# A change to a kernel

A Trainium2 kernel in Tile. Each change is traced through the code before it is run; then its result is given, and at the end why.

## The inputs

From the reference program:

~~~python
D_MODEL = 2048
BATCH = 1
SEQ = 512
DEPTH = 1
DEC_BATCH = 8
DEC_SEQ = 8
PAST_LEN = 512
PAGE_SIZE = 128
N_HEADS = 8
N_KV_HEADS = 2
HEAD_DIM = 128
GROUP = N_HEADS // N_KV_HEADS
D_ATTN = N_HEADS * HEAD_DIM
D_KV = N_KV_HEADS * HEAD_DIM
IDX_HEADS = 8
IDX_DIM = 64
TOPK_MAX = 256
Q_BLOCK = 128
N_BUCKETS = 32
MAX_DISTANCE = 128
D_CONV = D_MODEL // 2
CONV_WIDTH = 31
EPS = 1e-6
NEG = -1e30
SPLITS = (('q', D_ATTN), ('k', D_KV), ('v', D_KV), ('z_attn', D_ATTN),
          ('q_idx', IDX_HEADS * IDX_DIM), ('k_idx', IDX_DIM), ('w_idx', IDX_HEADS),
          ('glu_val', D_CONV), ('glu_gate', D_CONV), ('z_conv', D_CONV),
          ('gate_attn', D_MODEL), ('gate_conv', D_MODEL))
D_IN = sum(w for _, w in SPLITS)
kernel_name = 'dsa_conformer_gated_hybrid_step'
_first_inputs = setup_inputs
_narrow_inputs = setup_inputs
~~~

The reference program's inputs, by name, type and shape:

~~~text
x_prompt: float32 [1, 512, 2048]
x_sample: float32 [8, 8, 2048]
cache_k: float32 [1, 40, 128, 2, 128]
cache_v: float32 [1, 40, 128, 2, 128]
cache_kidx: float32 [1, 40, 128, 64]
state_conv: float32 [1, 8, 30, 1024]
page_table: int32 [8, 4]
ln_g: float32 [1, 2048]
w_in: float32 [1, 2048, 10312]
conv_w: float32 [1, 31, 1024]
conv_b: float32 [1, 1024]
conv_norm_g: float32 [1, 1024]
conv_norm_b: float32 [1, 1024]
w_pw: float32 [1, 1024, 1024]
b_pw: float32 [1, 1024]
w_up_attn: float32 [1, 1024, 2048]
w_up_conv: float32 [1, 1024, 2048]
w_out: float32 [1, 2048, 2048]
rel_bias: float32 [32, 8]
final_g: float32 [2048]
~~~

## The kernel

This version passes the check below. Parts that the changes do not touch are left out, as marked.

~~~python
import math
from contextlib import ExitStack, contextmanager, nullcontext
import numpy as np
import concourse.bass as bass
import concourse.tile as tile
from concourse import mybir
F32 = mybir.dt.float32
R = mybir.dt.float32r
BF = mybir.dt.bfloat16
I32 = mybir.dt.int32
AF = mybir.ActivationFunctionType
OP = mybir.AluOpType
AX = mybir.AxisListType
PSUM = bass.MemoryType.PSUM
DRAM = bass.MemoryType.DRAM
D = 2048
SEQ = 512
NB = 8
TS = 8
T = SEQ + NB * TS
HS = (slice(0, 256), slice(256, T))
T2 = T // 2
TS2 = (slice(0, T2), slice(T2, T))
HN = (256, T - 256)
NH = 8
PAST = 512
D_IN = 10312
C_Q, C_K, C_V, C_Z, C_QI, C_KI = 0, 1024, 1280, 1536, 2560, 3072
C_GV, C_GG, C_ZC, C_GA, C_GC = 3144, 4168, 5192, 6216, 8264
CW = 31
EPS = 1e-6
FMAX = float(np.finfo(np.float32).max)
LOW = -3.0e38
NEG = -1e30
BL = 648
NWARM = 20
NZ = 6
CO = {}
def _consts():
    n = 0
    parts = []
    def add(name, a):
        nonlocal n
        f = np.zeros((128, a.shape[1]), np.float32)
        f[: a.shape[0]] = a
        CO[name] = (n, n + a.shape[1])
        n += a.shape[1]
        parts.append(f)
    add("ident", np.eye(128))
    r = np.arange(128)
# ... lines 51 to 70 left out
    add("bucket", (np.arange(32)[:, None] == bucket[None, :]).astype(np.float32))
    return np.concatenate(parts, 1)
CONSTS = _consts()
def build(tc, I, O):
    nc = tc.nc
    v, s, g, pe = nc.vector, nc.scalar, nc.gpsimd, nc.tensor
    dma = nc.sync.dma_start
# ... lines 78 to 80 left out
    def pri(level):
        old = tc.cur_priority
        start = level * 1000000 + count.get(level, 0)
        tc.cur_priority = start
        yield
        count[level] = count.get(level, 0) + tc.cur_priority - start
        tc.cur_priority = old
    def ap(h, off, dims):
        return bass.AP(tensor=h.tensor, offset=h.offset + off, ap=[list(d) for d in dims])
    per = ctx.enter_context(tc.tile_pool(name="per", bufs=1))
    ps = ctx.enter_context(tc.tile_pool(name="ps", bufs=1, space=PSUM))
    dr = ctx.enter_context(tc.tile_pool(name="dr", bufs=1, space=DRAM))
    def pw(name="pw"):
        return ps.tile([128, 512], F32, name=name, tag="w", bufs=3)
    def po(name="po"):
        return ps.tile([128, 512], F32, name=name, tag="o", bufs=1)
    def st(name="st"):
        return per.tile([128, T], F32, name=name, tag="st", bufs=3)
    zs_d = dr.tile([NH, 128, T], F32, name="zs_d")
    q_d = dr.tile([NH, 128, T], F32, name="q_d")
    dw_d = dr.tile([8, 128, T], F32, name="dw_d")
    s_d = dr.tile([8, 128, T], F32, name="s_d")
    a_d = dr.tile([NH, 128, T], F32, name="a_d")
    zc_d = dr.tile([8, 128, T], F32, name="zc_d")
    ga_d = dr.tile([16, 128, T], F32, name="ga_d")
    gc_d = dr.tile([16, 128, T], F32, name="gc_d")
    row_d = dr.tile([8, BL], F32, name="row_d")
    bias_d = dr.tile([8, 128 * BL], F32, name="bias_d")
    ncc = CONSTS.shape[1]
    cst = per.tile([128, CO["expand"][0]], F32, name="cst")
    def C(name, p=128):
        a, b = CO[name]
        return cst[:p, a:b]
    ident = C("ident")
    more = []
    def raw_tile():
        if more and turn[0] % 2:
            t = more[0].tile([128, 8, 128], F32, name="wx", tag="wx", bufs=2)
        else:
            t = per.tile([128, 8, 128], F32, name="wraw", tag="wraw", bufs=2)
        turn[0] += 1
        return t
    turn = [0]
    def weight_unit(w, width, c0, n, kt0, lvl=0):
        with pri(lvl) if lvl is not None else nullcontext():
            raw = raw_tile()
            dma(raw[:, :, :n], ap(w, kt0 * 128 * width + c0, [[width, 128], [128 * width, 8], [1, n]]))
            return split(raw, n)
    def split(raw, n=128):
        k = raw.shape[1]
        hi = per.tile([128, 8, 128], R, name="whi", tag="whi", bufs=3)[:, :k, :n]
        s.copy(hi, raw[:, :, :n])
        lo = per.tile([128, 8, 128], R, name="wlo", tag="wlo", bufs=3)[:, :k, :n]
        v.tensor_sub(lo, raw[:, :, :n], hi.bitcast(F32))
        return hi, lo
    def strassen(pool, w, width, ca, cb, A, ev, kts=16, lvl=6, EV=1):
        n = kts // 2
        with pri(0):
            raws = []
            for c0, half, tag in ((ca, 0, "wraw"), (cb, 0, "wraw"), (ca, 1, "wx"), (cb, 1, "wx")):
                t = (per.tile([128, 8, 128], F32, name="wraw", tag="wraw", bufs=2) if tag == "wraw" else
                     pool.tile([128, 8, 128], F32, name="wx", tag="wx", bufs=2))[:, :n]
                dma(t, ap(w, half * n * 128 * width + c0, [[width, 128], [128 * width, n], [1, 128]]))
                raws.append(t)
            b11, b12, b21, b22 = raws
            t1 = pool.tile([128, 8, 128], F32, name="t1", tag="wt", bufs=2)[:, :n]
            t2 = pool.tile([128, 8, 128], F32, name="t2", tag="wt", bufs=2)[:, :n]
        def product(raw, x):
            p = ps.tile([128, 512], F32, name="mms", tag="mm", bufs=4)[:, :T2]
            with pri(0):
                hi, lo = split(raw)
            with pri(lvl):
                for k in range(n):
                    for j, (a, part) in enumerate(((hi, 0), (hi, 1), (lo, 0))):
                        pe.matmul(p, a[:, k], A[x](part, k), start=(k == 0 and j == 0), stop=(k == n - 1 and j == 2))
            return p
        def kept():
            return pool.tile([128, T2], F32, name="sk", tag="sk", bufs=5)
        k1, k5, u2, v2 = (kept() for _ in range(4))
        def add(out, a, b):
            with pri(EV):
                v.tensor_add(out, a, b)
        p = product(b11, "A11")
        with pri(EV):
            s.copy(k1, p)
        with pri(0):
            v.tensor_sub(t1, b12, b11)
        p = product(t1, "S1")
        with pri(EV):
            s.copy(k5, p)
        with pri(0):
            v.tensor_sub(t2, b22, t1)
        p = product(t2, "S2")
        add(u2, p, k1)
        p = product(b22, "S4")
        with pri(0):
            v.tensor_sub(b22, b22, b12)
        add(v2, u2, k5)
        add(v2, p, v2)
        with pri(EV):
            ev(0, 1, v2)
        p = product(b21, "A12")
        with pri(0):
            v.tensor_sub(b21, b21, t2)
        add(k1, p, k1)
        with pri(EV):
            ev(0, 0, k1)
        p = product(b22, "S3")
        add(u2, p, u2)
        add(k5, u2, k5)
        with pri(EV):
            ev(1, 1, k5)
        p = product(b21, "A22")
        add(u2, p, u2)
        with pri(EV):
            ev(1, 0, u2)
    def block(w, width, c0, x, n=128, kts=16, lvl=6, hs=(0, 1), units=None):
        p = {h: ps.tile([128, 512], F32, name=f"mm{h}", tag="mm", bufs=4) for h in hs}
        for u in range(kts // 8):
            hi, lo = units[u] if units else weight_unit(w, width, c0, n, u * 8)
            with pri(lvl):
                for k in range(8):
                    kt = u * 8 + k
                    for j, (a, part) in enumerate(((hi, 0), (hi, 1), (lo, 0))):
                        for h in hs:
                            pe.matmul(p[h][:n, :HN[h]], a[:, k, :n], x(part, kt, h),
                                      start=(kt == 0 and j == 0), stop=(kt == kts - 1 and j == 2))
        return p
    def halves(p):
        return [(p[h][:, :HN[h]], HS[h]) for h in range(2)]
    def rsqrt(pool, var, shape, tag, tiles=None, last=True):
        if tiles:
            r, t = tiles
        else:
            r = pool.tile(shape, F32, name="rs_r", tag=tag + "r", bufs=2)
            t = pool.tile(shape, F32, name="rs_t", tag=tag + "t", bufs=2)
# ... lines 217 to 221 left out
        if not last:
            return r, t
        v.tensor_mul(r, r, t)
        return r
    X = [per.tile([128, 2, 8, T], R, name=f"x{i}", tag=f"x{i}") for i in range(2)]
    xk = lambda part, kt: X[kt // 8][:, part, kt % 8]
    cp = per.tile([128, 8, 36], F32, name="cp")
    idx = per.tile([128, 8], I32, name="idx")
    TILES = [(i * 128, 128) for i in range(4)] + [(512, 64)]
    def xrows(i):
        return (ap(I["x_prompt"], i * 128 * D, [[D, 128], [1, D]]) if i < 4
                else ap(I["x_sample"], 0, [[D, 64], [1, D]]))
    with tc.tile_pool(name="p0", bufs=1) as p0, pri(-1):
        one = p0.tile([128, 1], F32, name="one")
        v.memset(one, 1.0)
        s.activation(one, one, AF.Sqrt)
        ptr = p0.tile([128, 32], I32, name="ptr")
        ptf = p0.tile([128, 8], F32, name="ptf")
        xt = [p0.tile([128, D], F32, name=f"xt{i}") for i in range(5)]
        ss = p0.tile([128, 5, 3], F32, name="ss")
        g.memset(ss, 0.0)
        glin = p0.tile([16, 128], F32, name="glin")
        gcol = p0.tile([128, 16], F32, name="gcol")
        def load(i):
            for cs in (slice(0, D // 2), slice(D // 2, D)):
                dma(xt[i][:TILES[i][1], cs], xrows(i)[:, cs])
        wz = p0.tile([128, 512], BF, name="wz")
        v.memset(wz, 0.0)
        pz = ps.tile([128, 512], F32, name="pz", tag="o", bufs=1)
        for _ in range(NWARM):
# ... lines 252 to 256 left out
        dma(ptr, ap(I["page_table"], 0, [[0, 128], [1, 32]]))
        units = [weight_unit(I["w_in"], D_IN, C_KI, 72, u, lvl=None) for u in (0, 8)]
        for i in (2, 3, 4):
            load(i)
        dma(cst[:, 128:], ap(I["consts"], 128, [[ncc, 128], [1, CO["expand"][0] - 128]]))
        pt = ps.tile([128, 512], F32, name="pt", tag="w", bufs=3)
        pe.transpose(pt[:, :16], glin, ident[:16, :16])
        v.tensor_copy(gcol, pt[:, :16])
        PT_TAGS = (("mm", "w"), ("w", "w", "w", "o"))
        SQ = [[("A", 0, 1024), ("D", 1024, 2048)], [("A", 0, 1024), ("A", 1024, 1536), ("D", 1536, 2048)]] + \
             [[("A", 0, 1024), ("D", 1024, 2048)]] * 2 + [[("A", 0, 1024), ("A", 1024, 1536), ("D", 1536, 2048)]]
        SCALE = [(0, 1, "D"), (1, 3, "P"), (3, 4, "D"), (4, 8, "P"), (8, 12, "P"), (12, 16, "P")]
        junk = p0.tile([128, 2, D // 2], BF, name="junk")
        for h, tiles in enumerate(((0, 1), (2, 3, 4))):
            for i in tiles:
                n = TILES[i][1]
                for k, (eng, c0, c1) in enumerate(SQ[i]):
                    x, out = xt[i][:n, c0:c1], ss[:n, i, k:k + 1]
                    if eng == "A":
                        s.activation(junk[:n, 0, :c1 - c0], x, AF.Square, accum_out=out)
                    else:
                        v.scalar_tensor_tensor(junk[:n, 1, :c1 - c0], x, 1.0, x, op0=OP.mult, op1=OP.mult,
                                               accum_out=out)
            m = len(tiles)
            var, rt, rr = (p0.tile([128, 3], F32, name=nm, tag=nm, bufs=2)[:, :m] for nm in ("var", "rt", "rr"))
            with pri(-2):
                v.tensor_reduce(var, ss[:, tiles[0]:tiles[0] + m], AX.X, OP.add)
                v.tensor_scalar(var, var, 1.0 / D, EPS, op0=OP.mult, op1=OP.add)
                s.activation(rt, var, AF.Sqrt)
# ... lines 286 to 289 left out
                for c0, c1, eng in SCALE:
                    for k, i in enumerate(tiles):
                        x = xt[i][:TILES[i][1], c0 * 128:c1 * 128]
                        n = TILES[i][1]
                        (g if eng == "P" else v).tensor_scalar(x, x, rr[:n, k:k + 1], rt[:n, k:k + 1],
                                                               op0=OP.mult, op1=OP.mult)
            for kt in range(16):
                tag = PT_TAGS[h][kt % len(PT_TAGS[h])]
                pt = ps.tile([128, 512], F32, name="pt", tag=tag, bufs={"mm": 4, "w": 3, "o": 1}[tag])
                for i in tiles:
                    t0, n = TILES[i]
                    pe.transpose(pt[:, t0 - h * 256:t0 - h * 256 + n], xt[i][:n, kt * 128:(kt + 1) * 128],
                                 ident[:n, :n])
                o = xk(0, kt)[:, HS[h]]
                src = pt[:, :HN[h]]
                s.activation(o, src, AF.Copy, scale=gcol[:, kt:kt + 1])
                v.scalar_tensor_tensor(xk(1, kt)[:, HS[h]], src, gcol[:, kt:kt + 1], o.bitcast(F32),
                                       op0=OP.mult, op1=OP.subtract)
        for q in range(4):
# ... lines 309 to 311 left out
        v.tensor_copy(idx, ptf)
    xin = lambda part, kt, h: xk(part, kt)[:, HS[h]]
    win = lambda c0, n=128, lvl=6: block(I["w_in"], D_IN, c0, xin, n, 16, lvl)
    p1c = tc.tile_pool(name="p1", bufs=1)
    p1 = p1c.__enter__()
    pAc = tc.tile_pool(name="pA", bufs=1)
    pA = pAc.__enter__()
    CH, TK, EV = 3, 5, 1
    with pri(CH):
        cs2 = p1.tile([128, 512], F32, name="cs2", tag="L", bufs=2)
        dma(cs2[:64], ap(I["consts"], CO["expand"][0], [[ncc, 64], [1, 512]]))
        expand = p1.tile([64, 512], BF, name="expand")
        v.tensor_copy(expand, cs2[:64])
        hsum = p1.tile([128, 4, 64], F32, name="hsum", tag="PT", bufs=2)
        dma(hsum, ap(I["consts"], CO["hsum"][0], [[ncc, 128], [64, 4], [1, 64]]))
        onehot = p1.tile([32, BL], F32, name="onehot", tag="A")
        dma(onehot, ap(I["consts"], CO["bucket"][0], [[ncc, 32], [1, BL]]))
        rb = p1.tile([32, 8], F32, name="rb")
        dma(rb, I["rel_bias"])
        brow = p1.tile([8, BL], F32, name="brow", tag="ktok")
# ... lines 332 to 337 left out
        bias_s = p1.tile([128, 520], F32, name="bias_s")
        for b2 in range(2):
            dma(bias_s[b2 * 64:(b2 + 1) * 64], ap(bias_d, 7, [[128 * BL, 8], [BL - 1, 8], [1, 520]]))
    def gather(out, cache, width, b):
        src = ap(cache, 0, [[width, 40 * 32], [1, width]])
        return g.indirect_dma_start(out=out, out_offset=None, in_=src,
                                    in_offset=bass.IndirectOffsetOnAxis(ap=idx[:, b:b + 1], axis=0))
    p = block(I["w_in"], D_IN, C_KI, xin, 72, units=units)
    kwQ = p1.tile([128, T + 512], F32, name="kwQ", tag="kcT", bufs=2)
    kwT = kwQ[:72, :T]
    QB = kwQ[:, T:].rearrange("p (j c) -> p j c", j=4)
    kst = p1.tile([128, SEQ], R, name="kst", tag="kcT", bufs=2)
    KN = p1.tile([128, 4, 8], F32, name="KN")
    kwt = p1.tile([128, 5, 72], F32, name="kwt")
    wsc = p1.tile([128, 4, 8], F32, name="wsc")
    wcol = p1.tile([128, 4], F32, name="wcol")
    wsel = p1.tile([128, 4, 64], F32, name="wsel", tag="aTs")
    SC = 0.125 / math.sqrt(8.0)
    with pri(EV):
        for src, sl in halves(p):
            s.copy(kwT[:, sl], src[:72])
    with pri(CH):
        s.copy(kst[:64], kwT[:64, :SEQ])
# ... lines 361 to 373 left out
        wt = p1.tile([128, 4, 8], F32, name="wt", tag="PN")
        v.tensor_tensor(wt, pt[:, :32].rearrange("p (j h) -> p j h", j=4),
                        C("hmask")[:, None, :].to_broadcast([128, 4, 8]), op=OP.mult)
        v.tensor_reduce(wcol, wt, AX.X, OP.add)
        for j in range(4):
            v.tensor_scalar(wsel[:, j, :], hsum[:, j, :], wcol[:, j:j + 1], SC, op0=OP.mult, op1=OP.mult)
        dma(ap(O["kidx_prompt"], 0, [[64, 128], [128 * 64, 4], [1, 64]]), kwt[:, :4, :64])
        dma(ap(O["kidx_sample"], 0, [[64, 64], [1, 64]]), kwt[:64, 4, :64])
    NW, NQ = SEQ - 128, T - 128
    qa = pA.tile([128, 2, 6, NW], R, name="qa")
    qb = p1.tile([128, 2, 2, NW], R, name="qb", tag="A")
    qdup = lambda part, h: qa[:, part, h] if h < 6 else qb[:, part, h - 6]
    qi = p1.tile([128, 4, 64], F32, name="qi", tag="qsm")
    for c in range(4):
        p = ps.tile([128, 512], F32, name="mm1", tag="mm", bufs=4)
        for u in range(2):
            hi, lo = weight_unit(I["w_in"], D_IN, C_QI + 128 * c, 128, u * 8)
            with pri(6):
                for k in range(8):
                    kt = u * 8 + k
                    for j, (a, part) in enumerate(((hi, 0), (hi, 1), (lo, 0))):
                        pe.matmul(p[:, :NQ], a[:, k], xk(part, kt)[:, 128:],
                                  start=(kt == 0 and j == 0), stop=(kt == 15 and j == 2))
        with pri(EV):
            s.copy(qi[:, c], p[:, NW:NQ])
            for e in range(2):
# ... lines 400 to 403 left out
                for o in (slice(0, 64), slice(64, 128)):
                    v.tensor_sub(lo[o], p[rows, :NW], hi[rows].bitcast(F32))
    with pri(CH):
        v.memset(QB, 0.0)
        qs = qi.rearrange("p c (j e t) -> p e j c t", j=4, e=2)
# ... lines 409 to 415 left out
    with pri(CH):
        sc[4] = p1.tile([64, 6 + 520], F32, name="sc4")
        acc = po()
        accn = pw()
        for j in range(4):
            kic = p1.tile([128, 2, 256], F32, name="kic", tag="zt", bufs=2)
            for e in range(2):
                gather(kic[:, e, :], I["cache_kidx"], 256, 2 * j + e)
            kip = p1.tile([128, 4, 2, 64], F32, name="kip", tag="bt", bufs=2)
# ... lines 425 to 428 left out
            kt_ = p1.tile([128, 512], F32, name="kicT", tag="PT", bufs=2)
# ... lines 430 to 432 left out
            rl = p1.tile([128, 520], F32, name="rl", tag="L", bufs=2)
# ... lines 434 to 442 left out
    def scores(i):
        W = 128 * (i + 1)
        t = p1.tile([128, W], F32, name=f"sc{i}")
        sc[i] = t
        with pri(CH):
            for h in range(8):
# ... lines 449 to 452 left out
                rl = p1.tile([128, 520], F32, name="rl", tag="L", bufs=2)
# ... lines 454 to 460 left out
    def select(i, rounds):
        t = sc[i]
        n = t.shape[0]
        with pri(TK):
            for _ in range(rounds):
                m8 = p1.tile([128, 8], F32, name="m8", tag="m8", bufs=2)
                v.max(m8[:n], t)
                v.match_replace(out=t, in_to_replace=m8[:n], in_values=t, imm_value=-FMAX)
# ... lines 469 to 474 left out
    am = p1.tile([64, T], BF, name="am")
    with pri(TK):
        v.tensor_scalar(am[:, :512], sc[4][:, 6:518], -FMAX, NEG, op0=OP.not_equal, op1=OP.mult)
        t8 = p1.tile([64, 8], F32, name="t8")
# ... lines 479 to 482 left out
    kh = p1.tile([128, 2, SEQ], R, name="kh")
    kl = p1.tile([128, 2, SEQ], R, name="kl")
    kTs = p1.tile([128, 2, 64], F32, name="kTs")
    vt = p1.tile([128, 5, 256], F32, name="vt")
    vT = [None, None]
    def tokens(dst, srcs, kv):
        for i, (t0, n) in enumerate(TILES):
            pt = pw()
            pe.transpose(pt[:n, :128], srcs[:, t0:t0 + n], ident)
            s.copy(dst[:n, i, kv * 128:(kv + 1) * 128], pt[:n, :128])
    def put_tokens(op_, os_, src):
        dma(ap(op_, 0, [[256, 128], [128 * 256, 4], [1, 256]]), src[:, :4])
        dma(ap(os_, 0, [[256, 64], [1, 256]]), src[:64, 4])
    ktok = p1.tile([128, 5, 256], F32, name="ktok", tag="ktok")
# ... lines 497 to 519 left out
    pBc = tc.tile_pool(name="pB", bufs=1, side="right")
# ... lines 521 to 528 left out
    qsm = p1.tile([128, 8, 8, 8], F32, name="qsm", tag="qsm")
    with pri(CH):
        qss = p1.tile([128, NH, 64], F32, name="qss", tag="zt", bufs=2)
        dma(qss, ap(q_d, 512, [[T, 128], [128 * T, NH], [1, 64]]))
        v.tensor_copy(qsm.rearrange("p b h t -> p h b t"), qss.rearrange("p h (b t) -> p h b t", b=8))
    def silu_store(c0, dst):
        p = win(c0)
        z = st("z")
        with pri(EV):
            for src, sl in halves(p):
                s.activation(z[:, sl], src, AF.Sigmoid)
            for src, sl in halves(p):
                v.tensor_mul(z[:, sl], z[:, sl], src)
            dma(dst, z)
    def gate_store(c0, dst):
        p = win(c0)
        z = st("gt")
        with pri(EV):
            for src, sl in halves(p):
                s.activation(z[:, sl], src, AF.Sigmoid)
            dma(dst, z)
    with pri(CH):
        cpar = p1.tile([35, 1024], F32, name="cpar", tag="kcT", bufs=2)
# ... lines 552 to 562 left out
    def conv_tile(c, pair=None):
        sg = st("sg")
        u = pB.tile([128, 30 + SEQ + 8 * 38], F32, name="u", tag="u", bufs=2)
# ... lines 566 to 580 left out
        else:
            held = {}
            def ev(i, b, x):
                if b == 1:
                    held[i] = x
                    return
                s.activation(sg[:, TS2[i]], x, AF.Sigmoid)
                if i == 0:
                    v.tensor_mul(up[:, 30:30 + T2], held[0], sg[:, :T2])
                else:
                    v.tensor_mul(up[:, 30 + T2:], held[1][:, :SEQ - T2], sg[:, T2:SEQ])
                    v.tensor_mul(us[:, :, 30:], held[1][:, SEQ - T2:].rearrange("p (b t) -> p b t", b=8),
                                 sg[:, SEQ:].rearrange("p (b t) -> p b t", b=8))
            pair(C_GG + 128 * c, C_GV + 128 * c, ev)
        with pri(CH):
            stt = pB.tile([120, 2, 128], F32, name="stt", tag="stt", bufs=2)
# ... lines 597 to 601 left out
            tail = pB.tile([128, 94], F32, name="tail", tag="tail")
# ... lines 603 to 606 left out
            utok = pB.tile([94, 128], F32, name="utok", tag="utok")
# ... lines 608 to 612 left out
        with pri(TK):
            dw = pB.tile([128, T], F32, name="dw", tag="dw", bufs=2)
# ... lines 615 to 623 left out
            for b in (0, 4):
                x = us[:, b:b + 4, :8]
                x = bass.AP(tensor=x.tensor, offset=x.offset, ap=[list(x.ap[0]), [38, 4], [1, 8], [1, CW]])
                tp = pB.tile([128, 4, 8, CW], F32, name="tp", tag="tp")
# ... lines 628 to 631 left out
    SCALE = 128 ** -0.5
    def softmax(Lt, W, mx):
        nm = p1.tile([128, 1], F32, name="nm", tag="nm", bufs=4)
        v.tensor_scalar(nm, mx, -1.0, None, op0=OP.mult)
        sm = p1.tile([128, 1], F32, name="sm", tag="sm", bufs=4)
        s.activation(Lt[:, :W], Lt[:, :W], AF.Exp, bias=nm, accum_out=sm)
        ri = p1.tile([128, 1], F32, name="ri", tag="ri", bufs=4)
        v.reciprocal(ri, sm)
        return ri
    def prompt_head(h):
        kv = h // 4
        got = {}
        def first(i):
            if i == 0:
                load()
            got[i] = scores_of(i)
        def second(i):
            if i == 0:
                got["out"] = po()
            values_of(i, got[i], got["out"])
            if i == 3:
                zt = got["zt"]
                v.tensor_mul(zt, got["out"], zt)
                dma(a_d[h][:, :512], zt)
        def load():
            bt = p1.tile([128, 512], F32, name="bt", tag="bt", bufs=2)
            dma(bt, ap(bias_d, h * 128 * BL + 135, [[BL - 1, 128], [1, 512]]))
            zt = p1.tile([128, 512], F32, name="zt", tag="zt", bufs=2)
            dma(zt, zs_d[h][:, :512])
            qf_ = p1.tile([128, 512], F32, name="qf", tag="qf", bufs=2)
            dma(qf_, q_d[h][:, :512])
            got.update(bt=bt, zt=zt, qf=qf_)
        def scores_of(i):
            bt, qf_ = got["bt"], got["qf"]
            W = 128 * (i + 1)
            S = pw()
            qf = qf_[:, i * 128:(i + 1) * 128]
            qh = p1.tile([128, 128], R, name="qh", tag="qh", bufs=2)
            ql = p1.tile([128, 128], R, name="ql", tag="ql", bufs=2)
# ... lines 671 to 674 left out
            Lt = p1.tile([128, T], F32, name="Lt", tag="L", bufs=2)
            v.scalar_tensor_tensor(Lt[:, :W], S[:, :W], SCALE, bt[:, 384 - 128 * i:], op0=OP.mult, op1=OP.add)
            mask = C("dmask") if i == 0 else sc[i]
            mx = p1.tile([128, 1], F32, name="mx", tag="mx", bufs=4)
            v.tensor_tensor_reduce(Lt[:, :W], Lt[:, :W], mask, 1.0, LOW, OP.add, OP.max, mx)
            ri = softmax(Lt, W, mx)
            s.activation(Lt[:, :W], Lt[:, :W], AF.Copy, scale=ri)
            return Lt
        def values_of(i, Lt, out):
            W = 128 * (i + 1)
            pt = pw()
            for b in range(i + 1):
                pe.transpose(pt[:, b * 128:(b + 1) * 128], Lt[:, b * 128:(b + 1) * 128], ident)
            PT = p1.tile([128, 512], F32, name="PT", tag="PT", bufs=2)
            s.copy(PT[:, :W], pt[:, :W])
            for b in range(i + 1):
                pe.matmul(out[:, i * 128:(i + 1) * 128], vt[:, b, kv * 128:(kv + 1) * 128],
                          PT[:, b * 128:(b + 1) * 128], start=(b == 0), stop=(b == i))
        return [(lambda i=i: first(i), lambda i=i: second(i)) for i in range(4)]
    aTs = p1.tile([128, NH, 64], F32, name="aTs", tag="aTs")
    def sample_group(G):
        got = {}
        def second():
            sample_values(G, *got["x"])
        def first():
            got["x"] = sample_scores(G)
        return [(first, second)]
    def sample_scores(G):
        vc = p1.tile([128, 2, 1024], F32, name="vc", tag="A")
        kcTs = []
        for b2 in range(2):
            b = 2 * G + b2
            gather(vc[:, b2, :], I["cache_v"], 1024, b)
            kc = p1.tile([128, 4, 256], F32, name="kc", tag="ktok")
            gather(kc.rearrange("p r f -> p (r f)"), I["cache_k"], 1024, b)
            kcT = p1.tile([128, 2, 512], F32, name="kcT", tag="kcT", bufs=2)
            kcTs.append(kcT)
            for kv in range(2):
                pt = pw()
# ... lines 714 to 716 left out
        SA = pw()
        SB = pw()
# ... lines 719 to 727 left out
        Lt = p1.tile([128, T], F32, name="Ls", tag="L", bufs=2)
# ... lines 729 to 732 left out
        mx = p1.tile([128, 1], F32, name="mx", tag="mx", bufs=4)
        v.tensor_reduce(mx, Lt, AX.X, OP.max)
        return Lt, softmax(Lt, T, mx), vc
    def sample_values(G, Lt, ri, vc):
        pt = pw()
# ... lines 738 to 741 left out
        PT = p1.tile([128, 4, 128], F32, name="PTs", tag="PT", bufs=2)
        s.copy(PT.rearrange("p r q -> p (r q)"), pt)
        PN = p1.tile([64, 128], F32, name="PN", tag="PN")
# ... lines 745 to 755 left out
        os_ = p1.tile([128, 128], F32, name="os_", tag="os", bufs=1)
# ... lines 757 to 764 left out
    def run(steps):
        for first, second in steps:
            first()
            if waiting:
                waiting.pop()()
            waiting.append(second)
    with pri(CH):
        for G in range(4):
# ... lines 773 to 779 left out
        zss = p1.tile([128, NH, 64], F32, name="zss", tag="zt", bufs=2)
        dma(zss, ap(zs_d, 512, [[T, 128], [128 * T, NH], [1, 64]]))
        v.tensor_mul(zss, zss, aTs)
        dma(ap(a_d, 512, [[T, 128], [128 * T, NH], [1, 64]]), zss)
        p1c.__exit__(None, None, None)
        conv_tile(4)
        silu_store(C_ZC, zc_d[0])
        conv_tile(5)
    pSc = tc.tile_pool(name="pS", bufs=1)
    pS = pSc.__enter__()
    p7c = tc.tile_pool(name="p7", bufs=1)
    s4 = p7c.__enter__().tile([128, 2, 8, T2], R, name="s4")
    p4c = tc.tile_pool(name="p4", bufs=1)
    p4 = p4c.__enter__()
    for c in range(1, NZ):
        silu_store(C_ZC + 128 * c, zc_d[c])
    s12 = pS.tile([128, 2, 2, 8, T2], R, name="s12", tag="big")
    s1, s2 = s12[:, 0], s12[:, 1]
    def quarter(i, k):
        return X[k][:, :, :, TS2[i]]
    def whole(dst, q, c):
        v.tensor_add(dst, q.bitcast(F32)[:, 0, c], q.bitcast(F32)[:, 1, c])
    def parts(dst, src, c):
        s.copy(dst[:, 0, c], src)
        v.tensor_sub(dst[:, 1, c], src, dst.bitcast(F32)[:, 0, c])
    with pri(CH):
        for q in range(4):
            c = slice(2 * q, 2 * q + 2)
            fs = [p4.tile([128, 2, T2], F32, name="f", tag="f", bufs=4) for _ in range(4)]
# ... lines 809 to 818 left out
        for q in range(4):
            c = slice(2 * q, 2 * q + 2)
            f0, f1 = (st("f").rearrange("p (k t) -> p k t", k=2) for _ in range(2))
            whole(f0, quarter(0, 0), c)
            whole(f1, quarter(1, 0), c)
            v.tensor_sub(f0, f0, f1)
            parts(quarter(1, 0), f0, c)
    p4c.__exit__(None, None, None)
    p3c = tc.tile_pool(name="p3", bufs=1)
    p3 = p3c.__enter__()
    XA = {"A11": lambda part, k: X[0][:, part, k, TS2[0]], "A12": lambda part, k: X[1][:, part, k, TS2[0]],
          "A22": lambda part, k: X[1][:, part, k, TS2[1]], "S3": lambda part, k: X[0][:, part, k, TS2[1]],
          "S1": lambda part, k: s1[:, part, k], "S2": lambda part, k: s2[:, part, k],
          "S4": lambda part, k: s4[:, part, k]}
    def silu_pair(c0, dst, j):
        z = [st("z") for _ in range(2)]
        def ev(i, b, x):
            s.activation(z[b][:, TS2[i]], x, AF.Sigmoid)
            v.tensor_mul(z[b][:, TS2[i]], z[b][:, TS2[i]], x)
            if i == 1:
                dma(dst[j + b], z[b])
        strassen(p3, I["w_in"], D_IN, c0 + 128 * j, c0 + 128 * (j + 1), XA, ev)
    def gate_pair(c0, dst, j):
        z = [st("gt") for _ in range(2)]
        def ev(i, b, x):
            s.activation(z[b][:, TS2[i]], x, AF.Sigmoid)
            if i == 1:
                dma(dst[j + b], z[b])
        strassen(p3, I["w_in"], D_IN, c0 + 128 * j, c0 + 128 * (j + 1), XA, ev)
    order = [("z", j) for j in range(NZ, 8, 2)] + [("a", j) for j in range(0, 16, 2)]
    order.insert(1, ("c", 6))
    order.insert(4, ("c", 7))
    order += [("c0", 0)] + [("g", j) for j in range(0, 16, 2)]
    for kind, j in order:
        if kind == "c":
            conv_tile(j, lambda ca, cb, ev: strassen(p3, I["w_in"], D_IN, ca, cb, XA, ev))
        elif kind == "z":
            silu_pair(C_ZC, zc_d, j)
        elif kind == "a":
            gate_pair(C_GA, ga_d, j)
        elif kind == "g":
            gate_pair(C_GC, gc_d, j)
        else:
            pBc.__exit__(None, None, None)
            p4c = tc.tile_pool(name="p5", bufs=1, side="right")
            p4 = p4c.__enter__()
            p5c = tc.tile_pool(name="p5b", bufs=1, side="right")
            p5 = p5c.__enter__()
    with pri(CH):
        ones = p5.tile([128, 128], F32, name="ones")
        v.memset(ones, 1.0 / 1024)
        for h in range(2):
            sl, n = TS2[h], T2
            dw = p4.tile([128, 8, T2], F32, name="dwl", tag="f")
            dma(dw, ap(dw_d, h * T2, [[T, 128], [128 * T, 8], [1, n]]))
            def tmp(name):
                return p5.tile([128, T2], F32, name=name, tag="lnt", bufs=5)
            acc = tmp("acc")
            v.tensor_add(acc, dw[:, 0], dw[:, 1])
            for c in range(2, 8):
                v.tensor_add(acc, acc, dw[:, c])
            pm = pw()
            pe.matmul(pm[:, :n], ones, acc, start=True, stop=True)
# ... lines 882 to 884 left out
            for c in range(8):
                v.tensor_sub(dw[:, c], dw[:, c], mean)
                sq = sqs if c == 0 else tmp("sq")
                s.activation(sq, dw[:, c], AF.Square)
                if c:
                    v.tensor_add(sqs, sqs, sq)
# ... lines 891 to 895 left out
            for c in range(8):
                x = dw[:, c]
                v.tensor_mul(x, x, rs)
                gk, bk = cp[:, c, 32:33], cp[:, c, 33:34]
# ... lines 900 to 903 left out
                if h == 0:
                    dma(s_d[c][:, sl], x)
        p5c.__exit__(None, None, None)
        p6c = tc.tile_pool(name="p6", bufs=1, side="right")
        p6 = p6c.__enter__()
        back = p6.tile([128, 8, T2], F32, name="back")
        dma(back, ap(s_d, 0, [[T, 128], [128 * T, 8], [1, T2]]))
        sT = pS.tile([128, 2, 8, T], R, name="sT", tag="big")
        for k in range(0, 8, 2):
            for h, x in ((0, back), (1, dw)):
                t = x[:, k:k + 2]
                s.copy(sT[:, 0, k:k + 2, TS2[h]], t)
                v.tensor_sub(sT[:, 1, k:k + 2, TS2[h]], t, sT.bitcast(F32)[:, 0, k:k + 2, TS2[h]])
    sx = lambda part, kt, h: sT[:, part, kt, HS[h]]
    p3c.__exit__(None, None, None)
    p7c.__exit__(None, None, None)
    p6c.__exit__(None, None, None)
    p4c.__exit__(None, None, None)
    p2c = tc.tile_pool(name="p2", bufs=1)
    p2 = p2c.__enter__()
    more.append(p2)
    def parts_of(dst, src_d):
        with pri(CH):
            for k in range(8):
                t = st("al")
                dma(t, src_d[k])
                s.copy(dst[:, 0, k], t)
                v.tensor_sub(dst[:, 1, k], t, dst.bitcast(F32)[:, 0, k])
        return lambda part, kt, h: dst[:, part, kt, HS[h]]
    ax = parts_of(per.tile([128, 2, 8, T], R, name="aT", tag="x0"), a_d)
    cT = per.tile([128, 2, 8, T], R, name="cT", tag="x1")
    cx = lambda part, kt, h: cT[:, part, kt, HS[h]]
    for c in range(8):
        with pri(CH):
            zc = p2.tile([128, T], F32, name="zc", tag="g1", bufs=2)
            dma(zc, zc_d[c])
        p = block(I["w_pw"], 1024, 128 * c, sx, kts=8)
        with pri(EV):
            for src, sl in halves(p):
                v.scalar_tensor_tensor(zc[:, sl], src, cp[:, c, 34:35], zc[:, sl], op0=OP.add, op1=OP.mult)
                s.copy(cT[:, 0, c, sl], zc[:, sl])
                v.tensor_sub(cT[:, 1, c, sl], zc[:, sl], cT.bitcast(F32)[:, 0, c, sl])
    m = pS.tile([128, 16, T], F32, name="m", tag="big")
    NE = 6
    me = p2.tile([128, 2, NE, HN[1]], R, name="me", tag="dw")
    for j in range(16):
        with pri(CH):
            ga = p2.tile([128, T], F32, name="ga", tag="g1", bufs=2)
            dma(ga, ga_d[j])
            gc = p2.tile([128, T], F32, name="gc", tag="g2", bufs=2)
            dma(gc, gc_d[j])
        pa = block(I["w_up_attn"], D, 128 * j, ax, kts=8)
        with pri(EV):
            for src, sl in halves(pa):
                v.tensor_mul(ga[:, sl], ga[:, sl], src)
        pc = block(I["w_up_conv"], D, 128 * j, cx, kts=8)
        with pri(EV):
            for src, sl in halves(pc):
                v.tensor_mul(gc[:, sl], gc[:, sl], src)
                v.tensor_add(m[:, j, sl], ga[:, sl], gc[:, sl])
            if j < NE:
                s.copy(me[:, 0, j], m[:, j, HS[1]])
                v.tensor_sub(me[:, 1, j], m[:, j, HS[1]], me.bitcast(F32)[:, 0, j])
    mh = per.tile([128, 16, T], R, name="mh", tag="x1")
    ml = per.tile([128, 16, T], R, name="ml", tag="x0")
    mx = lambda part, kt, h: (me[:, part, kt] if h and kt < NE else (ml if part else mh)[:, kt, HS[h]])
    with pri(EV):
        for h in (1, 0):
            sl = HS[h]
            for j in range(NE if h else 0, 16):
                s.copy(mh[:, j, sl], m[:, j, sl])
                (g if h == 0 else v).tensor_sub(ml[:, j, sl], m[:, j, sl], mh.bitcast(F32)[:, j, sl])
    ROWS = [[(0, 128), (128, 128)], [(256, 128), (384, 128), (512, 64)]]
    fg = p2.tile([128, D], F32, name="fg", tag="stt")
    with pri(CH):
        dma(fg, ap(I["final_g"], 0, [[0, 128], [1, D]]))
        one = p2.tile([128, 1], F32, name="one2")
        v.memset(one, 1.0)
        s.activation(one, one, AF.Sqrt)
    for h in (1, 0):
        y = pS.tile([128, 4, D], F32, name="y4", tag="big") if h else p2.tile([128, 2, D], F32, name="y2", tag="dw")
        ys = [y[:, i] for i in range(3 if h else 2)]
        ssq = p2.tile([128, 3, 5], F32, name="ssq", tag="ssq", bufs=2)
        with pri(CH):
            v.memset(ssq, 1.0)
            for i, (t0, n) in enumerate(ROWS[h]):
                src = (ap(I["x_prompt"], t0 * D, [[D, n], [1, D]]) if t0 < SEQ
                       else ap(I["x_sample"], 0, [[D, 64], [1, D]]))
                dma(ys[i][:n], src)
        def scale_g(cs):
            for i, (t0, n) in enumerate(ROWS[h]):
                v.tensor_mul(ys[i][:n, cs], ys[i][:n, cs], fg[:n, cs])
        def residual(j, p, lvl=6):
            with pri(EV):
                yt = st("yT")
                s.copy(yt[:, :HN[h]], p[h][:, :HN[h]])
            with pri(lvl):
                pt = pw()
                for i, (t0, n) in enumerate(ROWS[h]):
                    o = t0 - h * 256
                    pe.transpose(pt[:n, i * 128:(i + 1) * 128], yt[:, o:o + n], ident)
            with pri(EV):
# ... lines 1006 to 1009 left out
                if k is None:
                    return
                cs = slice((0, 512, 1024, 1536, 1920)[k], 128 * (j + 1))
                w = cs.stop - cs.start
                for i, (t0, n) in enumerate(ROWS[h]):
                    junk = p2.tile([128, 512], F32, name="junk", tag="g1", bufs=2)
                    if k == 4 and i == 0:
                        v.scalar_tensor_tensor(junk[:n, :w], ys[i][:n, cs], 1.0, ys[i][:n, cs], op0=OP.mult,
                                               op1=OP.mult, accum_out=ssq[:n, i, k:k + 1])
                    else:
                        s.activation(junk[:n, :w], ys[i][:n, cs], AF.Square, accum_out=ssq[:n, i, k:k + 1])
                if j < 15:
                    scale_g(cs)
        last = None
        for j in range(16):
            p = block(I["w_out"], D, 128 * j, mx, hs=(h,))
            if last:
                residual(*last)
            last = (j, p)
            if j >= 14:
                residual(*last, lvl=EV)
                last = None
        with pri(EV):
            tot = p2.tile([128, 3], F32, name="tot", tag="tot", bufs=2)
            v.tensor_reduce(tot, ssq, AX.X, OP.add)
            v.tensor_scalar(tot, tot, 1.0 / D, EPS, op0=OP.mult, op1=OP.add)
            r, t = rsqrt(p2, tot, [128, 3], "f", last=False)
            rs = p2.tile([128, 3], F32, name="rs", tag="rs", bufs=2)
            scale_g(slice(1920, D))
            for c0, c1 in ((0, 512), (512, 1024), (1024, 2048)):
                cs = slice(c0, c1)
                for i, (t0, n) in enumerate(ROWS[h]):
                    o = ys[i][:n, cs]
                    if i == 1:
                        s.activation(o, o, AF.Copy, scale=rs[:n, i:i + 1])
                    else:
                        v.tensor_scalar(o, o, r[:n, i:i + 1], t[:n, i:i + 1], op0=OP.mult, op1=OP.mult)
                        if c0 == 0 and i == 0:
                            v.tensor_mul(rs, r, t)
                    dst = (ap(O["y_prompt"], t0 * D + c0, [[D, n], [1, c1 - c0]]) if t0 < SEQ
                           else ap(O["y_sample"], c0, [[D, 64], [1, c1 - c0]]))
                    dma(dst, o)
    p2c.__exit__(None, None, None)
    pSc.__exit__(None, None, None)
    ctx.close()
_INS = ["x_prompt", "x_sample", "cache_k", "cache_v", "cache_kidx", "state_conv", "page_table", "ln_g", "w_in",
        "conv_w", "conv_b", "conv_norm_g", "conv_norm_b", "w_pw", "b_pw", "w_up_attn", "w_up_conv", "w_out",
        "rel_bias", "final_g"]
_OUTS = [("y_prompt", (1, 512, 2048)), ("y_sample", (8, 8, 2048)), ("k_prompt", (1, 1, 512, 2, 128)),
         ("v_prompt", (1, 1, 512, 2, 128)), ("kidx_prompt", (1, 1, 512, 64)), ("conv_prompt", (1, 1, 30, 1024)),
         ("k_sample", (1, 8, 8, 2, 128)), ("v_sample", (1, 8, 8, 2, 128)), ("kidx_sample", (1, 8, 8, 64)),
         ("conv_sample", (1, 8, 30, 1024))]
def kernel(**inputs):
# ... lines 1063 to 1065 left out
    arrays, I, O = {}, {}, {}
    for name in _INS:
        a = np.ascontiguousarray(inputs[name])
        arrays["in_" + name] = a
        I[name] = nc.dram_tensor("in_" + name, a.shape, mybir.dt.from_np(a.dtype), kind="ExternalInput").ap()
    arrays["in_consts"] = CONSTS
    I["consts"] = nc.dram_tensor("in_consts", CONSTS.shape, F32, kind="ExternalInput").ap()
    for name, shape in _OUTS:
        O[name] = nc.dram_tensor("out_" + name, shape, F32, kind="ExternalOutput").ap()
    with tile.TileContext(nc, schedule_with_timeline_sim=True) as tc:
        build(tc, I, O)
    r = _run(nc, [arrays], core_ids=[0])
    return tuple(r.results[0]["out_" + name] for name, _ in _OUTS)
~~~

## The check

Each version is built for the chip and then run in the instruction-level simulator with its race detector on. The run must end, and the outputs must be finite and agree with the reference within bounds. A version can fail by a data race, a semaphore race, a deadlock, NaN or inf, wrong values, a read of memory that it has not written, or a refusal by the build. The simulator fills memory that was never written with NaN and refuses most reads of bytes that still belong to an earlier tile. Tile gives a tile its slot at its first write; tiles of one tag take their slots in the order in which the code first writes them, while other ready work may be reordered; a deadlock over slots is found when the kernel is built. The race detector takes semaphore waits and drains, with what follows from them, as order. Queue order serves between TensorE's matmuls and transposes, except in the row-tile case below; on another engine it does not order a compute instruction's write after an earlier compute instruction's read, whatever the distance. It also counts as data races, when nothing orders them, two engines on one PSUM bank and 32-partition quadrant, reads included; two matmuls from different row tiles of one tiling mode into one bank and quadrant; and two Pool instructions in which different Q7 cores both read or both write the same 16 partitions, the cores being counted from each operand's start partition. A wait on an engine's compute instruction covers its earlier compute instructions. Most reads of SBUF or PSUM bytes last written under another tensor's name are refused, padding included.

## Change 1, to the kernel above

~~~diff
--- before.py
+++ after.py
@@ -143,8 +143,8 @@
                 dma(t, ap(w, half * n * 128 * width + c0, [[width, 128], [128 * width, n], [1, 128]]))
                 raws.append(t)
             b11, b12, b21, b22 = raws
-            t1 = pool.tile([128, 8, 128], F32, name="t1", tag="wt", bufs=2)[:, :n]
-            t2 = pool.tile([128, 8, 128], F32, name="t2", tag="wt", bufs=2)[:, :n]
+            t1 = pool.tile([128, n, 128], F32, name="t1", tag="wt", bufs=2)
+            t2 = pool.tile([128, n, 128], F32, name="t2", tag="wt", bufs=2)
         def product(raw, x):
             p = ps.tile([128, 512], F32, name="mms", tag="mm", bufs=4)[:, :T2]
             with pri(0):
@@ -922,20 +922,42 @@
     p2c = tc.tile_pool(name="p2", bufs=1)
     p2 = p2c.__enter__()
     more.append(p2)
-    def parts_of(dst, src_d):
-        with pri(CH):
-            for k in range(8):
-                t = st("al")
-                dma(t, src_d[k])
-                s.copy(dst[:, 0, k], t)
-                v.tensor_sub(dst[:, 1, k], t, dst.bitcast(F32)[:, 0, k])
-        return lambda part, kt, h: dst[:, part, kt, HS[h]]
-    ax = parts_of(per.tile([128, 2, 8, T], R, name="aT", tag="x0"), a_d)
+    pUc = tc.tile_pool(name="pU", bufs=1)
+    pU = pUc.__enter__()
+    aq = per.tile([128, 4, 2, 4, T2], R, name="aq", tag="x0")
+    asum = p2.tile([128, 3, 2, 4, T2], R, name="asum", tag="ss")
+    UA = {"A11": aq[:, 0], "A12": aq[:, 1], "A22": aq[:, 2], "S3": aq[:, 3],
+          "S1": asum[:, 0], "S2": asum[:, 1], "S4": asum[:, 2]}
+    with pri(CH):
+        for k in range(4):
+            t1, t2 = st("al"), st("al")
+            dma(t1, a_d[k])
+            dma(t2, a_d[k + 4])
+            x11, x21, x12, x22 = t1[:, TS2[0]], t1[:, TS2[1]], t2[:, TS2[0]], t2[:, TS2[1]]
+            def put(name, src):
+                o = UA[name]
+                s.copy(o[:, 0, k], src)
+                v.tensor_sub(o[:, 1, k], src, o.bitcast(F32)[:, 0, k])
+            def new():
+                return pU.tile([128, T2], F32, name="sk", tag="sk", bufs=5)
+            f1, f2, f3, f4 = (new() for _ in range(4))
+            put("A11", x11)
+            v.tensor_sub(f3, x11, x21)
+            put("S3", f3)
+            v.tensor_add(f1, x21, x22)
+            put("S1", f1)
+            v.tensor_sub(f2, f1, x11)
+            put("S2", f2)
+            put("A12", x12)
+            put("A22", x22)
+            v.tensor_sub(f4, x12, f2)
+            put("S4", f4)
+    XU = {a: (lambda part, k, o=o: o[:, part, k]) for a, o in UA.items()}
     cT = per.tile([128, 2, 8, T], R, name="cT", tag="x1")
     cx = lambda part, kt, h: cT[:, part, kt, HS[h]]
     for c in range(8):
         with pri(CH):
-            zc = p2.tile([128, T], F32, name="zc", tag="g1", bufs=2)
+            zc = pU.tile([128, T], F32, name="zc", tag="g1", bufs=2)
             dma(zc, zc_d[c])
         p = block(I["w_pw"], 1024, 128 * c, sx, kts=8)
         with pri(EV):
@@ -944,44 +966,52 @@
                 s.copy(cT[:, 0, c, sl], zc[:, sl])
                 v.tensor_sub(cT[:, 1, c, sl], zc[:, sl], cT.bitcast(F32)[:, 0, c, sl])
     m = pS.tile([128, 16, T], F32, name="m", tag="big")
-    NE = 6
-    me = p2.tile([128, 2, NE, HN[1]], R, name="me", tag="dw")
+    for j in range(0, 16, 2):
+        with pri(CH):
+            gas = []
+            for b in range(2):
+                ga = pU.tile([128, T], F32, name="ga", tag="g1", bufs=2)
+                dma(ga, ga_d[j + b])
+                gas.append(ga)
+        def ev(i, b, x):
+            v.tensor_mul(m[:, j + b, TS2[i]], gas[b][:, TS2[i]], x)
+        strassen(pU, I["w_up_attn"], D, 128 * j, 128 * (j + 1), XU, ev, kts=8)
+    m0 = per.tile([128, 2, 8, T], R, name="m0", tag="x0")
+    m1 = p2.tile([128, 2, 6, T], R, name="m1", tag="ss")
+    m2 = None
+    ms = [(m0, j) for j in range(8)] + [(m1, j) for j in range(6)]
+    def split_sum(j):
+        t, k = ms[j]
+        s.copy(t[:, 0, k], m[:, j])
+        v.tensor_sub(t[:, 1, k], m[:, j], t.bitcast(F32)[:, 0, k])
     for j in range(16):
         with pri(CH):
-            ga = p2.tile([128, T], F32, name="ga", tag="g1", bufs=2)
-            dma(ga, ga_d[j])
-            gc = p2.tile([128, T], F32, name="gc", tag="g2", bufs=2)
+            gc = pU.tile([128, T], F32, name="gc", tag="g2", bufs=2)
             dma(gc, gc_d[j])
-        pa = block(I["w_up_attn"], D, 128 * j, ax, kts=8)
-        with pri(EV):
-            for src, sl in halves(pa):
-                v.tensor_mul(ga[:, sl], ga[:, sl], src)
         pc = block(I["w_up_conv"], D, 128 * j, cx, kts=8)
         with pri(EV):
             for src, sl in halves(pc):
                 v.tensor_mul(gc[:, sl], gc[:, sl], src)
-                v.tensor_add(m[:, j, sl], ga[:, sl], gc[:, sl])
-            if j < NE:
-                s.copy(me[:, 0, j], m[:, j, HS[1]])
-                v.tensor_sub(me[:, 1, j], m[:, j, HS[1]], me.bitcast(F32)[:, 0, j])
-    mh = per.tile([128, 16, T], R, name="mh", tag="x1")
-    ml = per.tile([128, 16, T], R, name="ml", tag="x0")
-    mx = lambda part, kt, h: (me[:, part, kt] if h and kt < NE else (ml if part else mh)[:, kt, HS[h]])
+            v.tensor_add(m[:, j], m[:, j], gc)
+            if j < 14:
+                split_sum(j)
+    w1 = per.tile([128, 16 * T], R, name="w1", tag="x1")
+    m2 = w1[:, :4 * T].rearrange("p (a k t) -> p a k t", a=2, k=2)
+    ms += [(m2, 0), (m2, 1)]
     with pri(EV):
-        for h in (1, 0):
-            sl = HS[h]
-            for j in range(NE if h else 0, 16):
-                s.copy(mh[:, j, sl], m[:, j, sl])
-                (g if h == 0 else v).tensor_sub(ml[:, j, sl], m[:, j, sl], mh.bitcast(F32)[:, j, sl])
+        for j in (14, 15):
+            split_sum(j)
+    mx = lambda part, kt, h: ms[kt][0][:, part, ms[kt][1], HS[h]]
+    pUc.__exit__(None, None, None)
     ROWS = [[(0, 128), (128, 128)], [(256, 128), (384, 128), (512, 64)]]
-    fg = p2.tile([128, D], F32, name="fg", tag="stt")
+    fg = w1.bitcast(F32)[:, 4 * T + 2 * D:4 * T + 3 * D]
     with pri(CH):
         dma(fg, ap(I["final_g"], 0, [[0, 128], [1, D]]))
         one = p2.tile([128, 1], F32, name="one2")
         v.memset(one, 1.0)
         s.activation(one, one, AF.Sqrt)
     for h in (1, 0):
-        y = pS.tile([128, 4, D], F32, name="y4", tag="big") if h else p2.tile([128, 2, D], F32, name="y2", tag="dw")
+        y = pS.tile([128, 4, D], F32, name="y4", tag="big") if h else w1.bitcast(F32)[:, 4 * T:4 * T + 2 * D].rearrange("p (i c) -> p i c", i=2)
         ys = [y[:, i] for i in range(3 if h else 2)]
         ssq = p2.tile([128, 3, 5], F32, name="ssq", tag="ssq", bufs=2)
         with pri(CH):
~~~

### Trace

1. The diff, hunk by hunk.
 - `t1`, `t2` in `strassen`: full tile is now `[128, n, 128]`, tag `wt`, bufs 2.
 - `pU` opens above `p2`. `parts_of` goes; `aq` (tag `x0`), `asum` (`p2`, tag `ss`) and `f1..f4` (`pU`, tag `sk`) take seven Strassen operands from `a_d`.
 - `zc` moves to `pU`, tag `g1`.
 - `me` goes. A Strassen loop with `kts=8` writes `m`; `m0` (`x0`) and `m1` (`ss`) get the hi/lo split; `gc` moves to `pU`, tag `g2`.
 - `w1` (`x1`) holds `m2`, the `y2` rows and `fg`; `pU` exits.

2. Are the seven operands the right ones? T = 576, T2 = 288. The old map has A11, A12 and A22 as quarters. `whole(f0, quarter(0, 0), c)` and `whole(f1, quarter(1, 0), c)` with `v.tensor_sub(f0, f0, f1)` put A11 − A21 in S3's place. The new code has `v.tensor_sub(f3, x11, x21)` for S3, `f1 = x21 + x22`, `f2 = f1 - x11` and `f4 = x12 - f2`. Run through the products: k1 = A11·B11; v2 = S2·t2 + k1 + S1·t1 + S4·B22. Expanding S1 = A21+A22, S2 = S1−A11, S4 = A12−S2, t1 = B12−B11 and t2 = B22−t1 gives A11·B12 + A12·B22, the (0,1) block. The algebra holds.

3. Does `kts=8` address the weights rightly? n = 4; `half * n * 128 * width` starts at row 0 or 512; `a_d[k]` and `a_d[k + 4]` match those halves for k = 0, 1, 3. `split(raw)` takes `k = raw.shape[1]` = 4, and `t1` with shape `[128, 4, 128]` fits `b12`, already cut to 4. Products cover four k-tiles, with stop at k = 3, j = 2. This closes.

4. Does `ev` bind late? `strassen` calls it while building, in the same trip of j, so `j` and `gas` are current. The calls (0,1), (0,0), (1,1), (1,0) fill all four quarters of `m[:, j]` and `m[:, j+1]`. The later `v.tensor_add(m[:, j], m[:, j], gc)` follows through Tile's tracked dependencies, and `gc` is fully written by both `halves`.

5. Could slots deadlock? `st` has 3 buffers and needs 2 per k. `sk` has 5, with 4 live per trip, both for `f1..f4` and for `k1, k5, u2, v2`. `g1` has 2: `zc` tiles retire before the `gas` pair, and the pair is consumed inside its trip. `m` waits for `sT`, whose readers are the `w_pw` blocks traced earlier. `m0` waits for `aq`, `m1` for `asum`, and `w1` for `cT`; those readers all precede in code. No cycle appears.

6. Tile sizes per partition. `aq`: 4·2·4·288·4 = 36864, the same as `x0` before. `m0` and `w1`: 36864. `asum`: 3·2·4·288·4 = 27648; `m1`: 2·6·576·4 = 27648. Inside `w1`: `m2` takes words 0–2304, `y2` 2304–6400, `fg` 6400–8448, out of 9216. These are disjoint ranges, each written before it is read: `split_sum` for `m2`, and `dma` for rows and `fg`. In bounds.

7. `ms[kt]` at kt = 0, 7, 8, 13, 14, 15 gives `(m0,0)`, `(m0,7)`, `(m1,0)`, `(m1,5)`, `(m2,0)`, `(m2,1)`, all split before the `w_out` blocks. `ms` gains its last entries before `split_sum(14)`. This closes.

8. Does SBUF hold it? Add bytes while `p2` and `pU` are both open.
 - `per`: `st` 3·2304 = 6912; `wraw` 2·4096 = 8192; `whi` and `wlo` 6·4096 = 24576; `x0`, `x1` 73728; `cp` 1152; `idx` 32. Sum 114592, plus `cst`, whose width is in left-out lines but is at least 512 for `ident`.
 - `pS`: `big` 36864.
 - `p2`: `ss` 27648; `wx` 2·4096 = 8192, from `raw_tile` through `more[0]`; later `junk` under `g1`, 2·2048 = 4096.
 - `pU`: `sk` 5·1152 = 5760; `g1` 4608; `g2` 4608; `wx` 2·4096 = 8192, since the full eight planes are still allocated before `[:, :n]`; `wt` 2·2048 = 4096. Sum 27264.
 - Total: 114592 + 36864 + 39936 + 27264 = 218656, plus `cst`, `one2`, `ssq`, `tot` and the rest.

9. Against the limit: the Trainium skill's SBUF page gives 224 KiB active with 16 KiB for descriptor scratch, about 208 KiB = 212992 bytes. The total is 5664 bytes above, before `cst`. If `p2`'s `g1` could be placed after `pU` exits, 214560 plus `cst` remains, still above by at least 2080.

10. Is that tally sound, given a passing version? Do the old phases go over by the same count? With `p3` (5760 + 8192 + 8192 = 22144), `p7` 18432, `pS` 36864, `p4` 9216 and `p6` 9216: 95872, total 210464 plus `cst`, which fits 212992. The old last phase: `p2` is `wx` 8192, `dw` 16384, `stt` 8192, `g1` and `g2` 9216 = 41984, with `pS` 78848: well inside. The tally therefore admits the old code. The new last phase needs 36864 + 67200 = 104064 above `per`, about 8 KiB more than the largest of those old phases.

11. Does anything free space meanwhile? `p3`, `p7`, `p6` and `p4` exit before `p2` and are not counted. `pU` exits only after the last `split_sum`, so `g2` and `wx` of `pU` coexist with `ss` and `wx` of `p2`. Pool tags hold separate slots, and `wt` at half size was already counted. Only a reuse of one tag's bytes by another inside an open pool, or a smaller scratch reserve set in the left-out lines of `kernel`, would change the result; neither shows in print.

12. Engine legality: `v.tensor_mul(m[...], gas[...], x)` gets `x` from `sk` tiles in SBUF, and `s.copy` writes R tiles as before. The GpSimd subtract is removed, with no new Pool access. No race shows.

13. Forecast: arithmetic, dependencies and bounds close. The one fault is space: the tags of `p2` and `pU` together push the partition past 208 KiB, which the build would refuse before anything runs. The remaining doubt is how the builder lays out pools and the reserve.

Verdict before the run: the build refuses it (chance of passing: 35 in 100).

### Result

The version was refused by the build.

~~~text
ValueError: Not enough space for pool "pU" with 26.625 kb per partition, max_allocated=0 in MemoryType.SB. There was 18.6875 kb per partition left
  Pool allocated at kernel.py:926
  line 1106, in kernel: build(tc, I, O)
  line 1084, in build: ctx.close()
~~~

## Trying a fix

Step 8 found it: its 27264 bytes for `pU` are the message's 26.625 kb, against 18.6875 kb left, 8128 bytes short. The second `wx` pair costs 8192 bytes although `p2` already owns one, so `strassen` has to borrow that pair through `more`.

~~~diff
--- before.py
+++ after.py
@@ -140,5 +140,5 @@
             for c0, half, tag in ((ca, 0, "wraw"), (cb, 0, "wraw"), (ca, 1, "wx"), (cb, 1, "wx")):
                 t = (per.tile([128, 8, 128], F32, name="wraw", tag="wraw", bufs=2) if tag == "wraw" else
-                     pool.tile([128, 8, 128], F32, name="wx", tag="wx", bufs=2))[:, :n]
+                     (more[0] if more else pool).tile([128, 8, 128], F32, name="wx", tag="wx", bufs=2))[:, :n]
                 dma(t, ap(w, half * n * 128 * width + c0, [[width, 128], [128 * width, n], [1, 128]]))
                 raws.append(t)
~~~

`pU` falls to 19072 bytes, 18.625 kb, and fits with 64 bytes to spare; `p2` keeps its size because shape and buffer count match. The earlier products still find `more` empty. The shared tag could bring a slot deadlock, but each trip needs two `wx` tiles and they are used in code order. A fault hidden behind the refusal, in the `w1` views or the last phase, is the larger doubt. Chance of passing: 82 in 100.

The patched version was refused by the build.

~~~text
DOES NOT COMPILE: [INTERNAL_ERROR] [NCC_INLA001] Unhandled exception with message: === BIR verification failed ===
Reason: Instruction output is consumed by FP32r matmult I-15435 but is not rounded to FP32r
Instruction: I-15370
Opcode: DMACopy
Instruction Source: (DMACopy: I-15370)Source Kernel "kernel:"File "kernel.py",line 1009
Output index: 0
Argument AP:
Access Pattern: [[9216,128],[1,2048]]
Offset: 6400
Memory Location: {w1_15364}@SB<0,55264>(128x36864)#Internal DebugInfo: <w1_15364||[128, 9216]>
[cut]
~~~

### A second try, on top of the first

The first fault is gone: `pU` found its space, and the build now stops at a fault that the refusal hid. The message names a `DMACopy` into `w1` at offset 6400, 2048 wide. That is `fg`: 4 * 576 + 2 * 2048 = 6400. `w1` is float32r because `m2` in it feeds the `w_out` matmuls, while `fg` and the `y2` rows enter it as raw F32 through `bitcast`. The verifier reports the whole location, though the words are disjoint; its trace is cut after that. The change set this off by putting `m2`, `y2` and `fg` into one tile. A repair needs `m2` in its own R tile, and `w1` as F32. Once `pU` exits, 19136 bytes are free: `m2` takes 9216, whereas `y2` and `fg` take 24576 and have to stay in `x1`.

~~~diff
--- before.py
+++ after.py
@@ -996,14 +996,15 @@
             if j < 14:
                 split_sum(j)
-    w1 = per.tile([128, 16 * T], R, name="w1", tag="x1")
-    m2 = w1[:, :4 * T].rearrange("p (a k t) -> p a k t", a=2, k=2)
+    w1 = per.tile([128, 3 * D], F32, name="w1", tag="x1")
+    mx = lambda part, kt, h: ms[kt][0][:, part, ms[kt][1], HS[h]]
+    pUc.__exit__(None, None, None)
+    ROWS = [[(0, 128), (128, 128)], [(256, 128), (384, 128), (512, 64)]]
+    pV = ctx.enter_context(tc.tile_pool(name="pV", bufs=1, side="right"))
+    m2 = pV.tile([128, 2, 2, T], R, name="m2")
     ms += [(m2, 0), (m2, 1)]
     with pri(EV):
         for j in (14, 15):
             split_sum(j)
-    mx = lambda part, kt, h: ms[kt][0][:, part, ms[kt][1], HS[h]]
-    pUc.__exit__(None, None, None)
-    ROWS = [[(0, 128), (128, 128)], [(256, 128), (384, 128), (512, 64)]]
-    fg = w1.bitcast(F32)[:, 4 * T + 2 * D:4 * T + 3 * D]
+    fg = w1[:, 2 * D:3 * D]
     with pri(CH):
         dma(fg, ap(I["final_g"], 0, [[0, 128], [1, D]]))
@@ -1012,5 +1013,5 @@
         s.activation(one, one, AF.Sqrt)
     for h in (1, 0):
-        y = pS.tile([128, 4, D], F32, name="y4", tag="big") if h else w1.bitcast(F32)[:, 4 * T:4 * T + 2 * D].rearrange("p (i c) -> p i c", i=2)
+        y = pS.tile([128, 4, D], F32, name="y4", tag="big") if h else w1[:, :2 * D].rearrange("p (i c) -> p i c", i=2)
         ys = [y[:, i] for i in range(3 if h else 2)]
         ssq = p2.tile([128, 3, 5], F32, name="ssq", tag="ssq", bufs=2)
~~~

`w1` now feeds no matmul, and `m2` is written only by `s.copy` and `v.tensor_sub` with float32r outputs, so the rounding rule holds. `pV` opens after `pU` exits and takes 9216 of 19136 bytes; `w1` needs 24576 of the 36864 in `x1`. R and F32 tiles already take turns in `big`. The new risk is that `pV` sits on the right side and closes only with `ctx`; a fault that only the run can show also remains. Chance of passing: 83 in 100.

The patched version passed the check.

The run confirms that both refusals are gone and that the patched version passes in the simulator, though it was not run on a chip. The patch cures both faults. It gives up the separate `wx` slots for `strassen` in the last phase, so those loads take turns with the ones from `raw_tile`, and the part of the change that kept `m2` inside `w1`. The view for the `y2` rows was mended along with `fg`; no run tested either hunk alone.

## Why change 1 failed

Two rules decide the case, each borne out by a message. The tags of pools that are open together add up against the partition, each at its full unsliced shape. A tensor that float32r matmuls read may take no DMA of a kernel input through an F32 view, even in words that the matmuls do not read.

Before the change `strassen` was never called beside `p2`. `fg` and the `y2` rows had F32 tiles of their own, and `me` and `y2` shared only the slot `dw`.

On a chip. The build refuses this version, so no program exists and nothing reaches a chip.

The trace in hindsight. Steps 8 and 9 decided the first fault. Step 8's sum for `pU` holds to the byte, and its remark that `wx` keeps "the full eight planes" names the bytes that the first try moves.

Step 9's 5664 bytes over was a lower bound, as `cst` and small tiles were left open. The shortage of 8128 puts those at about 2,400 if the limit is about 208 KiB, which fits the 16 KiB reserve taken from the Trainium skill; how they divide still rests on left-out lines. Step 10's old phase, 210464 plus `cst`, is consistent with that.

Step 13's "The one fault is space" is wrong, as the second refusal shows. Step 6 rightly found the ranges in `w1` disjoint, but asked only about bounds and order, not about the rounding of what is written into a tensor that matmuls read. Step 12 looked at the `s.copy` writes to R tiles and not at the `dma` writes through `bitcast`.

To carry over. When a change calls a helper with a new pool while another pool stays open, add up every tag that the helper creates there at its unsliced shape times its buffer count, and look for the same tag already held in the other pool. When it packs several tiles into one, check also that no DMA of a kernel input writes through an F32 view into a tensor that float32r matmuls read.
